# A change to a kernel

A Trainium2 kernel in Tile for eight cores. Each change is traced through the code before it is run; then its result is given, and at the end why.

## The inputs

From the reference program:

~~~python
D_MODEL = 1024
BATCH = 1
SEQ = 512
DEPTH = 2
CHUNK = 64
HEAD_DIM = 64
A_Q_HEADS = 8
A_KV_HEADS = 2
A_WINDOW_CHUNKS = 1
B_CHANNELS = 512
B_CONV = 3
C_HEADS = 8
C_BACK_CHUNKS = 8
C_REL_MAX = 256
C_REL_SIZE = CHUNK + C_REL_MAX
D_FF = 2816
FFN_CONV = 3
ROPE_THETA = 10000.0
EPS = 1e-6
NEG_INF = -1e30
N_BRANCHES = 3
A_Q = A_Q_HEADS * HEAD_DIM
A_KV = A_KV_HEADS * HEAD_DIM
C_W = C_HEADS * HEAD_DIM
SPLIT_SIZES = (A_Q, A_KV, A_KV, B_CHANNELS, B_CHANNELS, B_CHANNELS, C_W, C_W, C_W, N_BRANCHES * D_MODEL)
IN_COLS = A_Q + 2 * A_KV + 3 * B_CHANNELS + 3 * C_W + N_BRANCHES * D_MODEL
kernel_name = "chunk_causal_hybrid_gated_trunk"
_drawn_inputs = setup_float32
def setup_float32(seed: int = 0) -> dict:
    key = jax.random.key(0)
    ks = jax.random.split(key, 16)
    f32 = jnp.float32
    def nrm(k, shape, scale):
        return jax.random.normal(k, shape, f32) * scale
    return {
        "x": nrm(ks[0], (BATCH, SEQ, D_MODEL), 1.0),
        "mix_norm_g": 1.0 + nrm(ks[1], (DEPTH, D_MODEL), 0.05),
        "w_in": nrm(ks[2], (DEPTH, D_MODEL, IN_COLS), D_MODEL ** -0.5),
        "attn_sinks": nrm(ks[3], (DEPTH, A_Q_HEADS), 1.0),
        "conv_b_w": nrm(ks[4], (DEPTH, B_CONV, B_CHANNELS), B_CONV ** -0.5),
        "rel_bias": nrm(ks[5], (DEPTH, C_HEADS, C_REL_SIZE), 0.2),
        "w_o_a": nrm(ks[6], (DEPTH, A_Q, D_MODEL), A_Q ** -0.5),
        "w_o_b": nrm(ks[7], (DEPTH, B_CHANNELS, D_MODEL), B_CHANNELS ** -0.5),
        "w_o_c": nrm(ks[8], (DEPTH, C_W, D_MODEL), C_W ** -0.5),
        "w_out": nrm(ks[9], (DEPTH, D_MODEL, D_MODEL), D_MODEL ** -0.5),
        "ffn_norm_g": 1.0 + nrm(ks[10], (DEPTH, D_MODEL), 0.05),
        "w_up": nrm(ks[11], (DEPTH, D_MODEL, 2 * D_FF), D_MODEL ** -0.5),
        "ffn_conv_w": nrm(ks[12], (DEPTH, FFN_CONV, 2 * D_FF), FFN_CONV ** -0.5),
        "w_down": nrm(ks[13], (DEPTH, D_FF, D_MODEL), D_FF ** -0.5),
        "final_norm_g": 1.0 + nrm(ks[14], (D_MODEL,), 0.05),
    }
def setup_float32(seed=0):
    import zlib
    import numpy as np
    out = dict(_drawn_inputs(seed))
    spreads = {}
    factors = {'attn_sinks': 8.0, 'rel_bias': 3.185}
    for name, (base, spread) in spreads.items():
        noise = np.random.default_rng([zlib.crc32(name.encode()), seed]).standard_normal(out[name].shape)
        drawn = base * np.exp(spread * noise) if base else spread * noise
        out[name] = __import__('jax').numpy.asarray(drawn.astype(out[name].dtype))
    for name, factor in factors.items():
        out[name] = (out[name] * factor).astype(out[name].dtype)
    return out
def setup_inputs():
    return {k: jnp.asarray(v).astype(jnp.bfloat16) for k, v in setup_float32(0).items()}
~~~

## The kernel

This version passes the check below.

~~~python
import ml_dtypes
import numpy as np
import concourse.bass as bass
from concourse import mybir
BF = mybir.dt.bfloat16
F32 = mybir.dt.float32
AF = mybir.ActivationFunctionType
OP = mybir.AluOpType
AX = mybir.AxisListType
ALL8 = ("core_a", "core_b", "hbm")
G8 = [list(range(8))]
D, S, H, L = 1024, 512, 256, 2
FL = 352
EPS = 1e-6
NEG = -1e30
def input_shard_spec():
    return {
        "attn_sinks": (None, ALL8),
        "conv_b_w": (None, None, ALL8),
        "rel_bias": (None, ALL8, None),
        "w_o_a": (None, None, ALL8),
        "w_o_b": (None, None, ALL8),
        "w_o_c": (None, None, ALL8),
        "w_out": (None, None, ALL8),
        "w_down": (None, ALL8, None),
    }
def _consts():
    half = 32
    inv = 10000.0 ** (-np.arange(half, dtype=np.float32) / half)
    ang = np.arange(S, dtype=np.float32)[None, :] * inv[:, None].astype(np.float32)
    cos = np.concatenate([np.cos(ang), np.cos(ang)], 0)
    sin = np.concatenate([-np.sin(ang), np.sin(ang)], 0)
    trig = np.concatenate([cos, sin], 1).astype(ml_dtypes.bfloat16)
    ident = np.eye(128, dtype=np.float32)
    flip = ident[::-1].copy()
    perm = np.zeros((128, 64), np.float32)
    for m in range(64):
        perm[(m + 32) % 64, m] = 1.0
    mats = np.concatenate([ident, flip, perm], 1).astype(ml_dtypes.bfloat16)
    return trig, mats
def kernel(tc, ins, outs):
    nc = tc.nc
    PE, DVE, ACT, SP, POOL = nc.tensor, nc.vector, nc.scalar, nc.sync, nc.gpsimd
    trig_np, mats_np = _consts()
    trig_d = nc.inline_tensor(trig_np, name="trig_c")
    mats_d = nc.inline_tensor(mats_np, name="mats_c")
    x_in, out = ins["x"], outs[0]
    I32 = mybir.dt.int32
    with (
        tc.sbuf_pool(name="const", bufs=1) as cp,
        tc.sbuf_pool(name="wts", bufs=1) as wp,
        tc.sbuf_pool(name="act", bufs=1) as ap,
        tc.sbuf_pool(name="tmp", bufs=2) as tp,
        tc.psum_pool(name="ps", bufs=1) as pp,
        tc.tile_pool(name="dram", bufs=1, space=bass.MemoryType.DRAM) as dp_,
    ):
        chain = []
        def load(out, in_, gap=3):
            i = SP.dma_start(out=out, in_=in_)
            if gap and len(chain) >= gap:
                tc.add_manual_dep(
                    i.ins,
                    chain[-gap].ins.name,
                    mybir.DependencyInfo(mybir.DependencyClass.Sync, mybir.DependencyReason.DATA),
                    reason="pace",
                )
            chain.append(i)
        xn = [cp.tile([128, D], BF, name=f"xn{i}") for i in range(4)]
        for i in range(2):
            load(xn[i][:], x_in[0, 128 * i : 128 * i + 128, :], 0)
        pid = SP.partition_id()
        mats = cp.tile([128, 320], BF, name="mats")
        ident, flip, perm = mats[:, 0:128], mats[:, 128:256], mats[0:64, 256:320]
        trig = cp.tile([64, 2 * S], BF, name="trig")
        prm0 = cp.tile([8, 128], BF, name="prm0")
        prm1 = cp.tile([8, 128], BF, name="prm1")
        fcw = cp.tile([12, FL], BF, name="fcw")
        bcw = cp.tile([6, 64], BF, name="bcw")
        snk_b = cp.tile([128, L], BF, name="snk_b")
        tabs = cp.tile([L, 320], BF, name="tabs")
        ACT.dma_start(out=mats[:], in_=mats_d[:, :])
        ACT.dma_start(out=tabs[:], in_=ins["rel_bias"].rearrange("l o c -> (l o) c"))
        ACT.dma_start(out=prm0[:], in_=ins["mix_norm_g"][0].rearrange("(k c) -> k c", k=8))
        ACT.dma_start(out=bcw[:], in_=ins["conv_b_w"].rearrange("l t c -> (l t) c"))
        ACT.dma_start(out=snk_b[:], in_=ins["attn_sinks"].rearrange("l o -> (l o)").partition_broadcast(128))
        ACT.dma_start(out=trig[:], in_=trig_d[:, :])
        ones = cp.tile([128, 1], BF, name="ones")
        DVE.memset(ones[:], 1.0 / D)
        DVE.memset(prm1[:], 0.0)
        warm = cp.tile([128, 1], F32, name="warm")
        ACT.activation(warm[:], ones[:], AF.Exp)
        W = [{} for _ in range(L)]
        def wtile(l, name, shape):
            W[l][name] = wp.tile(shape, BF, name=f"{name}{l}")
            return W[l][name]
        def win(l):
            return ins["w_in"][l].rearrange("(k p) c -> p k c", p=128)
        def load_qk(l, gap=3):
            qk = wtile(l, "qk", [128, 8, 4, 64])
            for n, off in enumerate((0, 2304, 512, 2816)):
                c0 = off + (pid // 4) * 64 if off == 512 else off + pid * 64
                load(qk[:, :, n, :], win(l)[:, :, bass.ds(c0, 64)], gap)
        def load_v(l, gap=3):
            v = wtile(l, "v", [128, 8, 2, 64])
            for n, off in enumerate((640, 3328)):
                c0 = off + (pid // 4) * 64 if off == 640 else off + pid * 64
                load(v[:, :, n, :], win(l)[:, :, bass.ds(c0, 64)], gap)
        def load_b(l, gap=3):
            b = wtile(l, "b", [128, 8, 3, 64])
            for n, off in enumerate((768, 1280, 1792)):
                load(b[:, :, n, :], win(l)[:, :, bass.ds(off + pid * 64, 64)], gap)
        def load_g(l, gap=3):
            g = wtile(l, "g", [128, 8, 3, 128])
            for n in range(3):
                for z in range(2):
                    load(g[:, 4 * z : 4 * z + 4, n, :], win(l)[:, 4 * z : 4 * z + 4, bass.ds(3840 + 1024 * n + pid * 128, 128)], gap)
        def load_o(l, gap=3):
            ac = wtile(l, "oac", [128, 8, 128])
            load(ac[0:64], ins["w_o_a"][l].rearrange("(r p) c -> p r c", p=64), gap)
            load(ac[64:128], ins["w_o_c"][l].rearrange("(r p) c -> p r c", p=64), gap)
            b = wtile(l, "ob", [128, 8, 128])
            for z in range(2):
                load(b[64 * z : 64 * z + 64], ins["w_o_b"][l].rearrange("(r p) c -> p r c", p=64), gap)
            o = wtile(l, "out", [128, 8, 128])
            load(o[:], ins["w_out"][l].rearrange("(r p) c -> p r c", p=128), gap)
        def load_up(l, gap=3):
            u = wtile(l, "up", [128, 8, 2, FL])
            w = ins["w_up"][l].rearrange("(k p) c -> p k c", p=128)
            for kk in range(2):
                for g in range(2):
                    load(u[:, 4 * kk : 4 * kk + 4, g, :], w[:, 4 * kk : 4 * kk + 4, bass.ds(g * 2816 + pid * FL, FL)], gap)
        def load_down(l, gap=3):
            d = wtile(l, "down", [128, 3, D])
            for j in range(3):
                m = 128 if j < 2 else 96
                load(d[0:m, j, :], ins["w_down"][l, 128 * j : 128 * j + m, :], gap)
        load_qk(0, 0)
        load_v(0, 6)
        load_b(0, 5)
        for i in range(2, 4):
            load(xn[i][:], x_in[0, 128 * i : 128 * i + 128, :], 5)
        xo = cp.tile([128, 4, 128], BF, name="xo")
        load(xo[:], x_in[0].rearrange("(t p) c -> p t c", p=128)[:, :, bass.ds(pid * 128, 128)], 5)
        own = (("mix_norm_g", 1), ("ffn_norm_g", 0), ("ffn_norm_g", 1))
        for n, (nm, l) in enumerate(own):
            SP.dma_start(out=prm1[n : n + 1], in_=ins[nm][l : l + 1, bass.ds(pid * 128, 128)])
        SP.dma_start(out=prm1[3:4], in_=ins["final_norm_g"].rearrange("(o c) -> o c", o=1)[:, bass.ds(pid * 128, 128)])
        for l in range(L):
            for g in range(2):
                r = (l * 2 + g) * 3
                SP.dma_start(out=fcw[r : r + 3], in_=ins["ffn_conv_w"][l, :, bass.ds(g * 2816 + pid * FL, FL)])
        load_g(0)
        load_o(0)
        load_up(0)
        load_down(0)
        snk = cp.tile([128, L], F32, name="snk")
        nsnk = cp.tile([128, L], F32, name="nsnk")
        fr = cp.tile([L, 640], BF, name="fr")
        frd = dp_.tile([L, 640], BF, name="frd")
        gw = cp.tile([128, L, 512], BF, name="gw")
        gcol0 = cp.tile([128, 8], F32, name="gcol0")
        gcol = cp.tile([128, 8], F32, name="gcol")
        fcol = cp.tile([128, 3, 12], F32, name="fcol")
        bcol = cp.tile([128, 6], F32, name="bcol")
        fd = [cp.tile([128, 3, 6, 128], BF, name=f"fd{l}") for l in range(L)]
        bd = cp.tile([128, 6, 64], BF, name="bd")
        def mm(dt=F32):
            return pp.tile([128, 512 if dt == F32 else 1024], dt, name="mm", tag="mm", bufs=2)
        def sm(dt=F32):
            return pp.tile([128, 512 if dt == F32 else 1024], dt, name="sm", tag="sm", bufs=2)
        def yt():
            return pp.tile([128, 512], F32, name="yt", tag="y", bufs=2)
        def at():
            return pp.tile([128, 512], F32, name="at", tag="at", bufs=2)
        def params_g0():
            pt = sm(BF)
            PE.transpose(pt[:, 0:8], prm0[:], ident[0:8, 0:8])
            DVE.tensor_copy(gcol0[:], pt[:, 0:8])
        def params_a():
            DVE.memset(fr[:, 575:640], 0.0)
            DVE.tensor_scalar_mul(fr[:, 0:255], tabs[:, 319:320].to_broadcast([L, 255]), 8.0)
            DVE.tensor_scalar_mul(fr[:, 255:575], tabs[:, ::-1], 8.0)
            ACT.dma_start(out=frd[:], in_=fr[:])
            for l in range(L):
                base = frd[l : l + 1, :]
                win_ap = bass.AP(tensor=base.tensor, offset=base.offset, ap=[[1, 128], [1, 512]])
                ACT.dma_start(out=gw[:, l, :], in_=win_ap)
            POOL.memset(gw[64:128, :, 448:512], NEG)
            DVE.tensor_copy(snk[:], snk_b[:])
            DVE.tensor_scalar_mul(nsnk[:], snk_b[:], -1.0)
        def params_b():
            pt = sm(BF)
            PE.transpose(pt[64:128, 0:6], bcw[:], ident[0:6, 0:6])
            DVE.tensor_copy(bcol[64:128, :], pt[64:128, 0:6])
            for n in range(6):
                DVE.tensor_scalar_mul(bd[64:128, n, :], ident[64:128, 64:128], bcol[64:128, n : n + 1])
        def params_c():
            pt = sm(BF)
            PE.transpose(pt[:, 0:8], prm1[:], ident[0:8, 0:8])
            DVE.tensor_copy(gcol[:], pt[:, 0:8])
            pt2 = sm(BF)
            for j in range(3):
                m = 128 if j < 2 else 96
                PE.transpose(pt2[0:m, 12 * j : 12 * j + 12], fcw[:, 128 * j : 128 * j + m], ident[0:12, 0:12])
            for j in range(3):
                m = 128 if j < 2 else 96
                DVE.tensor_copy(fcol[0:m, j, :], pt2[0:m, 12 * j : 12 * j + 12])
        def params_fd(l, eng):
            for j in range(3):
                m = 128 if j < 2 else 96
                for n in range(6):
                    eng.tensor_scalar_mul(fd[l][0:m, j, n, 0:m], ident[0:m, 0:m], fcol[0:m, j, 6 * l + n : 6 * l + n + 1])
        xres = cp.tile([128, S], F32, name="xres")
        QK = [cp.tile([128, 2, S], BF, name=f"QK{l}") for l in range(L)]
        QR = [cp.tile([64, 2, S], BF, name=f"QR{l}") for l in range(L)]
        VV = [cp.tile([128, 4, 2, 64], BF, name=f"VV{l}") for l in range(L)]
        VS = [cp.tile([128, 4, 64], BF, name=f"VS{l}") for l in range(L)]
        CU = [cp.tile([128, S + 2], BF, name=f"CU{l}") for l in range(L)]
        UU = [[cp.tile([128, 2, S + 2], BF, name=f"UU{l}_{j}") for j in range(3)] for l in range(L)]
        for l in range(L):
            POOL.memset(CU[l][64:128, 0:2], 0.0)
            POOL.memset(VS[l][64:128, 0, :], 0.0)
            for j in range(3):
                POOL.memset(UU[l][j][:, :, 0:2], 0.0)
        st = [{}, {}]
        def newton(h, v, n=2):
            y0 = tp.tile([128, n], I32, name="rq_y", tag="rq_y")
            DVE.tensor_scalar(y0[:], v[:].bitcast(I32), -0.5, float(0x5F3759DF), op0=OP.mult, op1=OP.add)
            y = y0[:].bitcast(F32)
            for it in range(2):
                a = tp.tile([128, n], F32, name="rq_a", tag=f"rq_a{it}")
                b = tp.tile([128, n], F32, name="rq_b", tag=f"rq_b{it}")
                y2 = tp.tile([128, n], F32, name="rq_n", tag=f"rq_n{it}")
                DVE.tensor_tensor(a[:], y, y, op=OP.mult)
                DVE.scalar_tensor_tensor(out=b[:], in0=a[:], scalar=-0.5, in1=v[:], op0=OP.mult, op1=OP.mult)
                if it == 1:
                    rb = tp.tile([128, n], BF, name="rb", tag="rb")
                    DVE.scalar_tensor_tensor(out=rb[:], in0=b[:], scalar=1.5, in1=y, op0=OP.add, op1=OP.mult)
                    st[h]["rb"] = rb
                DVE.scalar_tensor_tensor(out=y2[:], in0=b[:], scalar=1.5, in1=y, op0=OP.add, op1=OP.mult)
                y = y2[:]
            st[h]["rs"] = y2
        def start(h):
            t = ap.tile([128, 8, H + 2], BF, name=f"hx{h}", tag=f"xg{h}")
            st[h]["x"] = t
            ss = tp.tile([128, 2], F32, name="ss0", tag="ss0")
            for z in range(2):
                i = 2 * h + z
                ps = mm(BF)
                for k in range(8):
                    PE.transpose(ps[:, 128 * k : 128 * k + 128], xn[i][:, 128 * k : 128 * k + 128], ident)
                psv = ps[:].rearrange("p (k t) -> p k t", k=8)
                gb = gcol0[:].unsqueeze(2).to_broadcast([128, 8, 128])
                DVE.tensor_tensor(t[:, :, 128 * z : 128 * z + 128], psv, gb, op=OP.mult)
                junk = tp.tile([128, D], BF, name="junk", tag="junk", bufs=1)
                ACT.activation(junk[:], xn[i][:], AF.Square, accum_out=ss[:, z : z + 1])
            v = tp.tile([128, 2], F32, name="v0", tag="v0")
            DVE.tensor_scalar(v[:], ss[:], 1.0 / D, EPS, op0=OP.mult, op1=OP.add)
            newton(h, v)
        def load_own():
            ps = mm(BF)
            for i in range(4):
                PE.transpose(ps[:, 128 * i : 128 * i + 128], xo[:, i, :], ident)
            DVE.tensor_copy(xres[:], ps[:, 0:512])
        def exchange(dst, src, stream, a2a=False):
            with tc.collective(replica_groups=G8, shared_outs=[dst], sems=1, stream=stream) as cc:
                (recv,) = cc.sems
                if a2a:
                    inc = cc.remote_dma_broadcast_einops(dst, src, remote_sem=recv, rearrange="R p S f -> S p R f")
                else:
                    inc = cc.remote_dma_broadcast_einops(dst, src, remote_sem=recv, repeat="R p f -> S p R f")
                cc.wait_inc(recv, inc, acquire=[dst])
        def xupd(l, h, px, gi):
            xh = xres[:, H * h : H * h + H]
            DVE.scalar_tensor_tensor(out=xh, in0=px[:, 0:H], scalar=0.5, in1=xh, op0=OP.mult, op1=OP.add)
            xs = ap.tile([128, H + 2], BF, name=f"xs{h}", tag=f"xs{h}")
            sq = tp.tile([128, H], BF, name="sq", tag="sq")
            ACT.activation(sq[:], xh, AF.Square)
            DVE.tensor_scalar_mul(xs[:, 0:H], xh, gcol[:, gi : gi + 1])
            for t in range(2):
                PE.matmul(px[:, H + t : H + t + 1], lhsT=sq[:, 128 * t : 128 * t + 128], rhs=ones[:], start=True, stop=True)
            DVE.tensor_scalar_add(xs[:, H : H + 2], px[:, H : H + 2], EPS / 8)
            xg = ap.tile([128, 8, H + 2], BF, name=f"xg{h}", tag=f"xg{h}")
            exchange(xg[:], xs[:], f"s{h}")
            st[h]["x"] = xg
        def rs_chain(h):
            xg = st[h]["x"]
            v = tp.tile([128, 2], F32, name="v1", tag="v0")
            DVE.reduce_sum(v[:], xg[:, :, H : H + 2].rearrange("p r t -> p t r"), axis=AX.X)
            newton(h, v)
        def rr_pe(h, sq=True):
            rb = st[h]["rb"]
            ps = sm()
            for t in range(2):
                PE.matmul(ps[:, 128 * t : 128 * t + 128], lhsT=rb[:, t : t + 1].to_broadcast([128, 128]), rhs=ident, start=True, stop=True)
            rr = ap.tile([128, 1, H], BF, name=f"rr{h}", tag=f"rr{h}")
            ACT.activation(rr[:, 0, :], ps[:, 0:H], AF.Copy)
            st[h]["rr"] = rr
            if sq:
                r2 = ap.tile([128, H], BF, name=f"r2{h}", tag=f"r2{h}")
                ACT.activation(r2[0:64], ps[0:64, 0:H], AF.Copy)
                ACT.activation(r2[64:128], ps[64:128, 0:H], AF.Square)
                st[h]["r2"] = r2
        def qk_pe(l, h):
            x, w = st[h]["x"], W[l]["qk"]
            p = st[h]["pqk"] = mm()
            for n in range(2):
                for k in range(8):
                    PE.matmul(p[:, H * n : H * n + H], lhsT=w[:, k, 2 * n : 2 * n + 2, :], rhs=x[:, k, 0:H], start=k == 0, stop=k == 7)
        def qk_ev(l, h):
            c0 = H * h
            pv = st[h]["pqk"][:].rearrange("p (n t) -> p n t", n=2)
            DVE.tensor_tensor(QK[l][:, :, c0 : c0 + H], pv, st[h]["rr"][:].to_broadcast([128, 2, H]), op=OP.mult)
        def v_pe(l, h):
            x, w = st[h]["x"], W[l]["v"]
            p = yt()
            for t in range(2):
                for k in range(8):
                    PE.matmul(p[:, 128 * t : 128 * t + 128], lhsT=x[:, k, 128 * t : 128 * t + 128], rhs=w[:, k, :, :], start=k == 0, stop=k == 7)
            rs = st[h]["rs"]
            for t in range(2):
                ACT.activation(VV[l][:, 2 * h + t, :, :], p[:, 128 * t : 128 * t + 128].rearrange("p (b c) -> p b c", b=2), AF.Copy, scale=rs[:, t : t + 1])
            i = 2 * h
            ACT.activation(VS[l][0:64, i : i + 2, :], VV[l][0:64, i : i + 2, 0, :], AF.Copy)
            j = max(i - 1, 0)
            ACT.activation(VS[l][64:128, j + 1 : i + 2, :], VV[l][64:128, j : i + 1, 0, :], AF.Copy)
        def b_pe(l, h):
            x, w = st[h]["x"], W[l]["b"]
            p = st[h]["pb"] = mm()
            for k in range(8):
                PE.matmul(p[:, 0:H], lhsT=w[:, k, 0:2, :], rhs=x[:, k, 0:H], start=k == 0, stop=k == 7)
            for k in range(8):
                PE.matmul(p[64:128, H : 2 * H], lhsT=w[:, k, 2, :], rhs=x[:, k, 0:H], start=k == 0, stop=k == 7)
        def b_ev(l, h):
            p = st[h]["pb"]
            c0 = H * h
            bc = st[h]["bc"] = ap.tile([128, H], BF, name=f"bc{h}", tag=f"bc{h}")
            DVE.tensor_tensor(bc[:], p[:, 0:H], st[h]["r2"][:], op=OP.mult)
            DVE.tensor_tensor(CU[l][64:128, 2 + c0 : 2 + c0 + H], p[64:128, H : 2 * H], bc[64:128], op=OP.mult)
        def b_conv(l, h):
            c0 = H * h
            p = st[h]["pcb"] = sm()
            for t in range(3):
                PE.matmul(p[0:64, 0:H], lhsT=bd[64:128, 3 * l + t, :], rhs=CU[l][64:128, c0 + t : c0 + t + H], start=t == 0, stop=t == 2)
            ys, bc = st[h]["ys"], st[h]["bc"]
            for z in range(2):
                DVE.tensor_tensor(ys[64 * z : 64 * z + 64, 256:384], p[0:64, 128 * z : 128 * z + 128], bc[0:64, 128 * z : 128 * z + 128], op=OP.mult)
        def rope(l, h):
            c0 = H * h
            p = sm()
            qk = QK[l][0:64, :, c0 : c0 + H]
            PE.matmul(p[0:64, :], lhsT=perm, rhs=qk, start=True, stop=True)
            cos = trig[:, c0 : c0 + H].unsqueeze(1).to_broadcast([64, 2, H])
            sin = trig[:, S + c0 : S + c0 + H].unsqueeze(1).to_broadcast([64, 2, H])
            t1 = tp.tile([64, 2, H], BF, name="t1", tag="t1")
            t2 = tp.tile([64, 2, H], BF, name="t2", tag="t2")
            DVE.tensor_tensor(t1[:], qk, cos, op=OP.mult)
            DVE.tensor_tensor(t2[:], p[0:64, :].rearrange("p (n t) -> p n t", n=2), sin, op=OP.mult)
            DVE.tensor_tensor(QR[l][:, :, c0 : c0 + H], t1[:], t2[:], op=OP.add)
        def ys_alloc(l, h):
            st[h]["ys"] = ap.tile([128, 384], BF, name=f"ys{h}", tag=f"ys{h}")
        def c_score(l, h, t):
            i = 2 * h + t
            n = 128 * (i + 1)
            s = st[h][f"sc{t}"] = at()
            PE.matmul(s[:, 0:n], lhsT=QK[l][64:128, 0, 128 * i : 128 * i + 128], rhs=QK[l][64:128, 1, 0:n], start=True, stop=False)
            PE.matmul(s[:, 0:n], lhsT=flip, rhs=gw[:, l, 512 - n : 512], start=False, stop=True)
        def c_soft(l, h, t):
            n = 128 * (2 * h + t + 1)
            s = st[h][f"sc{t}"]
            mc = tp.tile([128, 1], F32, name="mxc", tag="mxc")
            DVE.reduce_max(mc[:], s[:, 0:n], axis=AX.X)
            nmc = tp.tile([128, 1], F32, name="nmc", tag="nmc")
            DVE.tensor_scalar_mul(nmc[:], mc[:], -0.125)
            pc = st[h][f"pc{t}"] = tp.tile([128, 512], BF, name="pc", tag="pc")
            sm1 = st[h][f"smc{t}"] = tp.tile([128, 1], F32, name="sumc", tag="sumc")
            ACT.activation(pc[:, 0:n], s[:, 0:n], AF.Exp, bias=nmc[:], scale=0.125, accum_out=sm1[:])
        def c_diag(l, h, t):
            rc = tp.tile([128, 1], F32, name="rcc", tag="rcc")
            DVE.reciprocal(rc[:], st[h][f"smc{t}"][:])
            dg = st[h][f"dg{t}"] = tp.tile([128, 128], BF, name="dgc", tag="dgc")
            DVE.tensor_scalar_mul(dg[:], ident, rc[:, 0:1])
        def c_tr(l, h, t):
            i = 2 * h + t
            p = at()
            for j in range(i + 1):
                PE.matmul(p[:, 128 * j : 128 * j + 128], lhsT=st[h][f"pc{t}"][:, 128 * j : 128 * j + 128], rhs=st[h][f"dg{t}"][:], start=True, stop=True)
            pts = st[h][f"pts{t}"] = tp.tile([128, 512], BF, name="ptsc", tag="ptsc")
            n = 128 * (i + 1)
            ACT.activation(pts[:, 0:n], p[:, 0:n], AF.Copy)
        def y_alloc(h):
            st[h]["yps"] = yt()
        def c_pv(l, h, t):
            i = 2 * h + t
            for j in range(i + 1):
                PE.matmul(st[h]["yps"][64:128, 128 * t : 128 * t + 128], lhsT=VV[l][:, j, 1, :], rhs=st[h][f"pts{t}"][:, 128 * j : 128 * j + 128], start=j == 0, stop=j == i)
        def a_score(l, h):
            q, k = QR[l][:, 0, :], QR[l][:, 1, :]
            s = st[h]["sa"] = sm()
            sav = s[:, 0:256].rearrange("p (t k) -> p t k", t=2)
            for t in range(2):
                k0 = 128 * (2 * h + t)
                if k0 == 0:
                    DVE.memset(sav[0:64, 0, 64:128], NEG)
                PE.matmul(sav[0:64, t, 0:64], lhsT=q[:, k0 : k0 + 64], rhs=k[:, k0 : k0 + 64], start=True, stop=True)
                if k0 > 0:
                    PE.matmul(sav[0:64, t, 64:128], lhsT=q[:, k0 : k0 + 64], rhs=k[:, k0 - 64 : k0], start=True, stop=True)
                PE.matmul(sav[64:128, t, :], lhsT=q[:, k0 + 64 : k0 + 128], rhs=k[:, k0 : k0 + 128], start=True, stop=True)
        def a_soft(l, h):
            sav = st[h]["sa"][:, 0:256].rearrange("p (t k) -> p t k", t=2)
            mx = tp.tile([128, 2], F32, name="mxa", tag="mxa")
            DVE.reduce_max(mx[:], sav, axis=AX.X)
            nm = tp.tile([128, 2], F32, name="nma", tag="nma")
            DVE.tensor_scalar(nm[:], mx[:], -0.125, nsnk[:, l : l + 1], op0=OP.mult, op1=OP.min)
            pa = st[h]["pa"] = tp.tile([128, 2, 128], BF, name="pa", tag="pa")
            sums = tp.tile([128, 2], F32, name="sumsa", tag="sumsa")
            for t in range(2):
                ACT.activation(pa[:, t, :], sav[:, t, :], AF.Exp, bias=nm[:, t : t + 1], scale=0.125, accum_out=sums[:, t : t + 1])
            es = tp.tile([128, 2], F32, name="es", tag="es")
            ACT.activation(es[:], nm[:], AF.Exp, bias=snk[:, l : l + 1])
            st[h]["sums"], st[h]["es"] = sums, es
        def a_diag(l, h):
            sums = st[h]["sums"]
            den = tp.tile([128, 2], F32, name="dena", tag="dena")
            DVE.tensor_tensor(den[:], sums[:], st[h]["es"][:], op=OP.add)
            DVE.reciprocal(den[:], den[:])
            dg = st[h]["dga"] = tp.tile([128, 2, 128], BF, name="dga", tag="dga")
            for t in range(2):
                DVE.tensor_scalar_mul(dg[:, t, :], ident, den[:, t : t + 1])
        def a_tr(l, h):
            p = sm()
            for t in range(2):
                PE.matmul(p[:, 128 * t : 128 * t + 128], lhsT=st[h]["pa"][:, t, :], rhs=st[h]["dga"][:, t, :], start=True, stop=True)
            pts = st[h]["ptsa"] = tp.tile([128, 256], BF, name="ptsa", tag="ptsa")
            ACT.activation(pts[:], p[:, 0:256], AF.Copy)
        def a_pv(l, h):
            y, pts = st[h]["yps"], st[h]["ptsa"]
            for t in range(2):
                i = 2 * h + t
                c = 128 * t
                PE.matmul(y[0:64, c : c + 64], lhsT=VS[l][:, i, :], rhs=pts[:, c : c + 64], start=True, stop=True)
                PE.matmul(y[0:64, c + 64 : c + 128], lhsT=VV[l][:, i, 0, :], rhs=pts[:, c + 64 : c + 128], start=True, stop=True)
        def y_send(l, h):
            ys = st[h]["ys"]
            ACT.activation(ys[:, 0:256], st[h]["yps"][:, 0:256], AF.Copy)
            yg = st[h]["yg"] = ap.tile([128, 8, 384], BF, name=f"yg{h}", tag=f"yg{h}")
            exchange(yg[:], ys[:], f"s{h}")
        def gates(l, h, n0, nn):
            x, w = st[h]["x"], W[l]["g"]
            if n0 == 0:
                st[h]["tg"] = ap.tile([128, 3, H], BF, name=f"tg{h}", tag=f"tg{h}")
            gl = tp.tile([128, 2, H], BF, name="gl", tag="gl")
            p = mm()
            for n in range(n0, n0 + nn):
                c = H * (n - n0)
                for k in range(8):
                    PE.matmul(p[:, c : c + H], lhsT=w[:, k, n, :], rhs=x[:, k, 0:H], start=k == 0, stop=k == 7)
            pv = p[:, 0 : nn * H].rearrange("p (n t) -> p n t", n=nn)
            DVE.tensor_tensor(gl[:, 0:nn, :], pv, st[h]["rr"][:].to_broadcast([128, nn, H]), op=OP.mult)
            ACT.activation(st[h]["tg"][:, n0 : n0 + nn, :], gl[:, 0:nn, :], AF.Tanh, scale=0.5)
        def mix(l, h):
            yg, tg, w = st[h]["yg"], st[h]["tg"], W[l]
            b0, b1 = mm(), mm()
            for r in range(8):
                PE.matmul(b0[:, 0:256], lhsT=w["oac"][0:64, r, :], rhs=yg[0:64, r, 0:256], start=r == 0, stop=r == 7)
                PE.matmul(b1[:, 0:256], lhsT=w["oac"][64:128, r, :], rhs=yg[64:128, r, 0:256], start=r == 0, stop=r == 7)
            for r in range(8):
                PE.matmul(b0[:, 256:384], lhsT=w["ob"][0:64, r, :], rhs=yg[0:64, r, 256:384], start=r == 0, stop=r == 7)
                PE.matmul(b1[:, 256:384], lhsT=w["ob"][64:128, r, :], rhs=yg[64:128, r, 256:384], start=r == 0, stop=r == 7)
            ma = tp.tile([128, H], BF, name="ma", tag="ma")
            mb = tp.tile([128, H], BF, name="mb", tag="mb")
            mc = tp.tile([128, H], BF, name="mc", tag="mc")
            DVE.scalar_tensor_tensor(out=ma[:], in0=tg[:, 0, :], scalar=1.0, in1=b0[:, 0:256], op0=OP.add, op1=OP.mult)
            DVE.scalar_tensor_tensor(out=mc[:], in0=tg[:, 2, :], scalar=1.0, in1=b1[:, 0:256], op0=OP.add, op1=OP.mult)
            for z, b in enumerate((b0, b1)):
                DVE.scalar_tensor_tensor(out=mb[:, 128 * z : 128 * z + 128], in0=tg[:, 1, 128 * z : 128 * z + 128], scalar=1.0, in1=b[:, 256:384], op0=OP.add, op1=OP.mult)
            DVE.tensor_tensor(ma[:], ma[:], mc[:], op=OP.add)
            ms = ap.tile([128, H], BF, name=f"ms{h}", tag=f"ms{h}")
            DVE.tensor_tensor(ms[:], ma[:], mb[:], op=OP.add)
            mg = ap.tile([128, 8, H], BF, name=f"mg{h}", tag=f"mg{h}")
            exchange(mg[:], ms[:], f"s{h}")
            st[h]["mg"] = mg
        def proj_out(l, h):
            px = yt()
            for r in range(8):
                PE.matmul(px[:, 0:H], lhsT=W[l]["out"][:, r, :], rhs=st[h]["mg"][:, r, :], start=r == 0, stop=r == 7)
            xupd(l, h, px, 1 + l)
        def up_pe(l, h, j):
            m = 128 if j < 2 else 96
            x = st[h]["x"]
            pu = st[h][f"pu{j}"] = yt() if j == 2 else mm()
            for g in range(2):
                for k in range(8):
                    PE.matmul(pu[0:m, H * g : H * g + H], lhsT=W[l]["up"][:, k, g, 128 * j : 128 * j + m], rhs=x[:, k, 0:H], start=k == 0, stop=k == 7)
        def up_ev(l, h, j):
            m = 128 if j < 2 else 96
            c0 = H * h
            pv = st[h][f"pu{j}"][0:m, :].rearrange("p (g t) -> p g t", g=2)
            DVE.tensor_tensor(UU[l][j][0:m, :, 2 + c0 : 2 + c0 + H], pv, st[h]["rr"][0:m].to_broadcast([m, 2, H]), op=OP.mult)
        def conv(l, h, j):
            m = 128 if j < 2 else 96
            c0 = H * h
            p = at()
            for g in range(2):
                for t in range(3):
                    PE.matmul(p[0:m, H * g : H * g + H], lhsT=fd[l][0:m, j, 3 * g + t, 0:m], rhs=UU[l][j][0:m, g, c0 + t : c0 + t + H], start=t == 0, stop=t == 2)
            th = tp.tile([128, H], BF, name="th", tag="th")
            ACT.activation(th[0:m], p[0:m, 0:H], AF.Tanh, scale=0.5)
            vb = tp.tile([128, H], BF, name="vb", tag="vb")
            ACT.activation(vb[0:m], p[0:m, H : 2 * H], AF.Copy)
            sl = tp.tile([128, H], BF, name="sl", tag="sl")
            DVE.scalar_tensor_tensor(out=sl[0:m], in0=th[0:m], scalar=1.0, in1=p[0:m, 0:H], op0=OP.add, op1=OP.mult)
            a = st[h][f"ac{j}"] = ap.tile([128, H], BF, name=f"ac{h}{j}", tag=f"ac{h}{j}")
            DVE.tensor_tensor(a[0:m], sl[0:m], vb[0:m], op=OP.mult)
        def down(l, h):
            w = W[l]["down"]
            dp = ap.tile([128, 8, H], BF, name=f"dp{h}", tag=f"mg{h}")
            for d2 in range(4):
                pd = mm() if d2 % 2 == 0 else yt()
                for z in range(2):
                    d = 2 * d2 + z
                    for j in range(3):
                        m = 128 if j < 2 else 96
                        PE.matmul(pd[:, H * z : H * z + H], lhsT=w[0:m, j, 128 * d : 128 * d + 128], rhs=st[h][f"ac{j}"][0:m], start=j == 0, stop=j == 2)
                ACT.activation(dp[:, 2 * d2 : 2 * d2 + 2, :], pd[:].rearrange("p (z t) -> p z t", z=2), AF.Copy)
            dr = ap.tile([128, 8, H], BF, name=f"dr{h}", tag=f"yg{h}")
            exchange(dr[:], dp[:], f"s{h}", a2a=True)
            st[h]["dr"] = dr
        def down_x(l, h):
            px = yt()
            for r in range(8):
                PE.matmul(px[:, 0:H], lhsT=ident, rhs=st[h]["dr"][:, r, :], start=r == 0, stop=r == 7)
            xupd(l, h, px, 0 if l == 0 else 3)
        def final(h):
            xg = st[h]["x"]
            rs_chain(h)
            rs = st[h]["rs"]
            for t in range(2):
                i = 2 * h + t
                ps = mm(BF)
                for k in range(8):
                    PE.transpose(ps[:, 128 * k : 128 * k + 128], xg[:, k, 128 * t : 128 * t + 128], ident)
                o = tp.tile([128, D], BF, name="ob", tag="ob")
                if t == 0:
                    DVE.tensor_scalar_mul(o[:], ps[:], rs[:, t : t + 1])
                else:
                    ACT.activation(o[:], ps[:], AF.Copy, scale=rs[:, t : t + 1])
                SP.dma_start(out=out[0, 128 * i : 128 * i + 128, :], in_=o[:])
        def att_in(l, h):
            qk_pe(l, h)
            rr_pe(h)
            v_pe(l, h)
            qk_ev(l, h)
            b_pe(l, h)
        def att_soft(l, h):
            ys_alloc(l, h)
            rope(l, h)
            c_score(l, h, 0)
            c_score(l, h, 1)
            c_soft(l, h, 0)
            c_soft(l, h, 1)
            a_score(l, h)
            a_soft(l, h)
            b_ev(l, h)
            c_diag(l, h, 0)
            c_diag(l, h, 1)
            a_diag(l, h)
        def att_out(l, h):
            y_alloc(h)
            b_conv(l, h)
            c_tr(l, h, 0)
            c_tr(l, h, 1)
            a_tr(l, h)
            c_pv(l, h, 0)
            c_pv(l, h, 1)
            a_pv(l, h)
            y_send(l, h)
        params_g0()
        params_a()
        start(0)
        for l in range(L):
            if l > 0:
                rs_chain(0)
            att_in(l, 0)
            if l > 0:
                down_x(l - 1, 1)
            else:
                params_b()
                start(1)
            att_soft(l, 0)
            if l == 0:
                att_in(l, 1)
            else:
                gates(l, 0, 0, 2)
            att_out(l, 0)
            if l == 0:
                gates(l, 0, 0, 2)
            gates(l, 0, 2, 1)
            if l > 0:
                rs_chain(1)
                att_in(l, 1)
                mix(l, 0)
            att_soft(l, 1)
            gates(l, 1, 0, 2)
            gates(l, 1, 2, 1)
            if l == 0:
                load_own()
                params_c()
                params_fd(0, DVE)
                mix(l, 0)
            att_out(l, 1)
            proj_out(l, 0)
            mix(l, 1)
            if l == 0:
                load_qk(1, 2)
                load_v(1, 2)
                load_b(1, 2)
                load_g(1, 2)
                load_o(1, 2)
                load_up(1, 2)
                load_down(1, 2)
            for h in range(2):
                rs_chain(h)
                up_pe(l, h, 0)
                rr_pe(h, False)
                up_ev(l, h, 0)
                up_pe(l, h, 1)
                up_ev(l, h, 1)
                conv(l, h, 0)
                if h == 0:
                    proj_out(l, 1)
                else:
                    down_x(l, 0)
                up_pe(l, h, 2)
                up_ev(l, h, 2)
                conv(l, h, 1)
                conv(l, h, 2)
                down(l, h)
                if l == 0 and h == 0:
                    params_fd(1, DVE)
        final(0)
        down_x(L - 1, 1)
        final(1)
~~~

## The check

Each version is built for the chip and then run in the instruction-level simulator with its race detector on. The run must end, and the outputs must be finite and agree with the reference within bounds. A version can fail by a data race, a semaphore race, a deadlock, NaN or inf, wrong values, a read of memory that it has not written, or a refusal by the build. The simulator fills memory that was never written with NaN and refuses most reads of bytes that still belong to an earlier tile. Tile gives a tile its slot at its first write; tiles of one tag take their slots in the order in which the code first writes them, while other ready work may be reordered; a deadlock over slots is found when the kernel is built.

## Change 1, to the kernel above

~~~diff
--- before.py
+++ after.py
@@ -460,7 +460,7 @@
             ACT.activation(st[h]["tg"][:, n0 : n0 + nn, :], gl[:, 0:nn, :], AF.Tanh, scale=0.5)
         def mix(l, h):
             yg, tg, w = st[h]["yg"], st[h]["tg"], W[l]
-            b0, b1 = mm(), mm()
+            b0, b1 = mm(), yt()
             for r in range(8):
                 PE.matmul(b0[:, 0:256], lhsT=w["oac"][0:64, r, :], rhs=yg[0:64, r, 0:256], start=r == 0, stop=r == 7)
                 PE.matmul(b1[:, 0:256], lhsT=w["oac"][64:128, r, :], rhs=yg[64:128, r, 0:256], start=r == 0, stop=r == 7)
@@ -575,69 +575,70 @@
             c_pv(l, h, 1)
             a_pv(l, h)
             y_send(l, h)
-        params_g0()
-        params_a()
-        start(0)
-        for l in range(L):
-            if l > 0:
-                rs_chain(0)
-            att_in(l, 0)
-            if l > 0:
-                down_x(l - 1, 1)
-            else:
-                params_b()
-                start(1)
-            att_soft(l, 0)
-            if l == 0:
-                att_in(l, 1)
-            else:
-                gates(l, 0, 0, 2)
-            att_out(l, 0)
-            if l == 0:
-                gates(l, 0, 0, 2)
-            gates(l, 0, 2, 1)
-            if l > 0:
-                rs_chain(1)
-                att_in(l, 1)
-                mix(l, 0)
-            att_soft(l, 1)
-            gates(l, 1, 0, 2)
-            gates(l, 1, 2, 1)
-            if l == 0:
-                load_own()
-                params_c()
-                params_fd(0, DVE)
-                mix(l, 0)
-            att_out(l, 1)
-            proj_out(l, 0)
-            mix(l, 1)
-            if l == 0:
-                load_qk(1, 2)
-                load_v(1, 2)
-                load_b(1, 2)
-                load_g(1, 2)
-                load_o(1, 2)
-                load_up(1, 2)
-                load_down(1, 2)
-            for h in range(2):
-                rs_chain(h)
-                up_pe(l, h, 0)
-                rr_pe(h, False)
-                up_ev(l, h, 0)
-                up_pe(l, h, 1)
-                up_ev(l, h, 1)
-                conv(l, h, 0)
-                if h == 0:
-                    proj_out(l, 1)
+        with tc.manual_schedule(engines={PE.engine, DVE.engine, ACT.engine}):
+            params_g0()
+            params_a()
+            start(0)
+            for l in range(L):
+                if l > 0:
+                    rs_chain(0)
+                att_in(l, 0)
+                if l > 0:
+                    down_x(l - 1, 1)
                 else:
-                    down_x(l, 0)
-                up_pe(l, h, 2)
-                up_ev(l, h, 2)
-                conv(l, h, 1)
-                conv(l, h, 2)
-                down(l, h)
-                if l == 0 and h == 0:
-                    params_fd(1, DVE)
-        final(0)
-        down_x(L - 1, 1)
-        final(1)
+                    params_b()
+                    start(1)
+                att_soft(l, 0)
+                if l == 0:
+                    att_in(l, 1)
+                else:
+                    gates(l, 0, 0, 2)
+                att_out(l, 0)
+                if l == 0:
+                    gates(l, 0, 0, 2)
+                gates(l, 0, 2, 1)
+                if l > 0:
+                    rs_chain(1)
+                    att_in(l, 1)
+                    mix(l, 0)
+                att_soft(l, 1)
+                gates(l, 1, 0, 2)
+                gates(l, 1, 2, 1)
+                if l == 0:
+                    load_own()
+                    params_c()
+                    params_fd(0, DVE)
+                    mix(l, 0)
+                att_out(l, 1)
+                proj_out(l, 0)
+                mix(l, 1)
+                if l == 0:
+                    load_qk(1, 2)
+                    load_v(1, 2)
+                    load_b(1, 2)
+                    load_g(1, 2)
+                    load_o(1, 2)
+                    load_up(1, 2)
+                    load_down(1, 2)
+                for h in range(2):
+                    rs_chain(h)
+                    up_pe(l, h, 0)
+                    rr_pe(h, False)
+                    up_ev(l, h, 0)
+                    up_pe(l, h, 1)
+                    up_ev(l, h, 1)
+                    conv(l, h, 0)
+                    if h == 0:
+                        proj_out(l, 1)
+                    else:
+                        down_x(l, 0)
+                    up_pe(l, h, 2)
+                    up_ev(l, h, 2)
+                    conv(l, h, 1)
+                    conv(l, h, 2)
+                    down(l, h)
+                    if l == 0 and h == 0:
+                        params_fd(1, DVE)
+            final(0)
+            down_x(L - 1, 1)
+            final(1)
~~~

### Trace

1. Hunks in order.
   - Hunk 1, in `mix`: `b0, b1 = mm(), mm()` becomes `b0, b1 = mm(), yt()`. It moves `b1` from PSUM tag "mm" (bufs=2) to tag "y" (bufs=2). Shape [128, 512] F32, one bank; columns 0:384 are used.
   - Hunk 2: the whole call sequence goes under `tc.manual_schedule(engines={PE.engine, DVE.engine, ACT.engine})`. The calls and their arguments are unchanged line for line. It touches the order on three engines, and through it every rotating tag. SP and POOL are not in the set.

2. Hunk 1, legality and space. `yt()` returns `pp.tile([128, 512], F32, ... tag="y", bufs=2)`, the same bytes as `mm()`. PSUM stays at 2+2+2+2 tiles of 2 KiB, which is 8 banks. PE writes `b1[:, 0:256]` and `b1[:, 256:384]`; DVE reads the same columns, one PSUM input per instruction (`tg` is SBUF). Every read column has been written.

3. Do the row tiles of `mix` collide? `b0` contracts rows 0:64 and `b1` rows 64:128, interleaved over r. The Trainium skill's PSUM page says that different row tiles must not write one bank together. `b0` and `b1` are two live tiles, hence two banks. Within each bank the group on 0:256 ends at r=7 before the group on 256:384 opens with `start=True`, so cleared written-bits do not cut an open group.

4. Hunk 2. What does a fixed order endanger? A tile's first write may wait for a slot whose holder is read later in the same fixed order. If at every first write, walking the code in order, fewer than `bufs` tiles of that tag still have accesses ahead, code order itself is an executable schedule and no cycle exists. So each tag is walked.

5. Tag "mm", layer 0. `start(0)`: two tiles, each read by DVE at once. `att_in(0,0)`: `pqk`, read by `qk_ev` there; then `pb`, live until `b_ev` in `att_soft(0,0)`. `start(1)` comes between and needs two tiles. Is that three? The z=0 tile is consumed by `DVE.tensor_tensor(t[...], psv, gb)` before the z=1 transposes, so the count is `pb` plus one. The z=1 tile takes the slot that the z=0 tile gave back, since slots come from a free pool and not by fixed rotation. `b_ev` is not needed for it.

6. Tag "mm", onward. `att_in(0,1)` leaves `pb` of h=1 live through `att_out(0,0)` and both `gates(0,0,...)`; each gates call holds one tile, total 2. `att_soft(0,1)` frees `pb`. `load_own` one, `mix(0,0)` one. The `up_pe` tiles are each followed by `up_ev`. In `down`, each `pd` is copied by ACT at once.

7. Tag "mm", layer 1, the tight place. `att_in(1,1)` leaves `pb`, and `mix(1,0)` follows before `att_soft(1,1)` runs `b_ev`. With both of `mix`'s tiles on "mm" the count would be `pb`, `b0`, `b1` = 3 against 2. With the new line it is `pb` and `b0` = 2. This closes only because of hunk 1.

8. Tag "y" with the new tenant. Order in layer 0: `v_pe(0,0)`, `v_pe(0,1)`, `yps` of h=0 (first written in `c_pv` or `a_pv`, read in `y_send`), `b1` of `mix(0,0)`, `yps` of h=1, `px` of `proj_out(0,0)`, `b1` of `mix(0,1)`. Each is consumed inside its own call or inside `att_out`, before the next. In the feed-forward loop come `px`, `pu2`, two `pd`s. Layer 1: `v_pe(1,0)`, `px` of `down_x(0,1)`, `yps`, `v_pe(1,1)`, `b1`, `yps`. The count never exceeds 1 live plus none waiting.

9. Tags "sm" and "at". `params_c` takes `pt`, copies it, then `pt2`. `a_score` is followed directly by `a_soft`. `b_conv` reads its tile itself, then `a_tr`. In "at", `c_score` t=0 and t=1 fill both slots; `c_soft` 0 and 1 empty them before `c_tr`. Both tags stay within 2.

10. SBUF tags of `tp`. `pc`, `sumc`, `dgc` and `ptsc` each hold t=0 and t=1 until `c_tr`, `c_diag`, `c_tr` and `c_pv`. Does another `att_soft` come before the matching `att_out`? Layer 0 has only `att_in(0,1)` between; layer 1 has gates. Later, h=1's pair is separated by gates, and in layer 0 by `load_own`, `params` and `mix(0,0)` too. None uses those tags. The newton tags: what is read of one half's `rs` and `rb` is read in `att_in`, in the feed-forward loop's `rr_pe` or in `final`, before the other half's newton.

11. Tags of `ap`, one slot each. `xg0`: `proj_out(0,0)` receives a new one after `gates(0,0,2,1)`, the last reader of the old. `down_x(0,0)` comes in the h=1 trip, after `up_pe(0,0,2)`. `xg1`: `proj_out(0,1)` follows `gates(0,1,...)`, and `down_x(0,1)` follows `up_pe(0,1,2)`. Tag `yg{h}` alternates `yg`→`mix`, `dr`→`down_x`; for h=1, `down_x(0,1)` precedes `y_send(1,1)`. Tag `mg{h}` alternates `mg`→`proj_out`, `dp`→exchange. `tg0` is read by `mix(0,0)` before `gates(1,0,0,2)`. All closed.

12. Does any consumer now stand ahead of its producer? `gcol` and `xres` come from `params_c` and `load_own`, before `proj_out(0,0)`; `bd` from `params_b` before `b_conv(0,0)`; `fd[0]` before `conv(0,0,0)`; `fd[1]` after `down(0,0)`, before layer 1. On ACT, the `frd` DMA waits for DVE's `fr`, which needs `tabs`, loaded earlier on ACT. `params_c` waits for plain `SP.dma_start` loads, and the pacing in `load` depends only on earlier loads; layer-1 weights have their own names.

13. Exchanges. PE may now stall at `mix` until eight cores have sent, but each send precedes its wait in the shared order, so no core waits for a send behind its own stall. The printed lines do not show which queue issues them. Semaphore waits are still generated by the framework, and the accesses themselves are unchanged, so no unordered pair appears.

14. Weighing. No fault was met on any tag. The riskiest access is `b0` of `mix(1,0)` with `pb` of h=1 still live; `b0, b1 = mm(), yt()` closes it at two slots. The second is the z=1 tile of `start(1)`, closed by the immediate DVE read. What remains is the builder's treatment of a fixed order around collectives. The forecast is that it passes.

Verdict before the run: it passes the check (chance of passing: 85 in 100).

### Result

The version passed the check.

## Why change 1 passed

A near version deadlocked:

~~~text
concourse.bass_interp.DeadlockException: Deadlock detected!
Tile mm_1620 (needed by I-1622, InstMatmult from kernel.py::466) is waiting for a slot of tag 'mm' (without tag= or offset=, a tile's tag is its name) of pool 'ps' (bufs=2); all of that tag's slots are held by mm_1602, mm_1619.
If the tiles on a line above must be live at the same time, raise bufs= for their tag or give some of them another tag.
Core 0, ins I-1623, InstMatmult from kernel.py::465 deadlocked waiting for instruction I-1622, InstMatmult from kernel.py::466 to start in instruction I-1623
[cut]
~~~

From that version to this one:

~~~diff
--- before.py
+++ after.py
@@ -461,5 +461,5 @@
         def mix(l, h):
             yg, tg, w = st[h]["yg"], st[h]["tg"], W[l]
-            b0, b1 = mm(), mm()
+            b0, b1 = mm(), yt()
             for r in range(8):
                 PE.matmul(b0[:, 0:256], lhsT=w["oac"][0:64, r, :], rhs=yg[0:64, r, 0:256], start=r == 0, stop=r == 7)
~~~

The order of PE, DVE and ACT is now the written one, so a tile's first write must not need a slot whose release waits, directly or through another engine, for instructions behind that write. The tightest place is layer 1. `att_in(l, 1)` ends with `b_pe`, whose tile `st[h]["pb"] = mm()` is read only by `b_ev` inside `att_soft(l, 1)`. `mix(l, 0)` stands between them. With `b0, b1 = mm(), mm()` three "mm" tiles must live at once under `bufs=2`: `pb`, `b0`, `b1`.

The near version's message fits. `mm_1620`, needed by the `mix` matmul into `b1`, waits for a slot while `mm_1602` and `mm_1619` hold both; these are `pb` of half 1 and `b0`: the 16 numbers between 1602 and 1619 fit the 16 matmuls of `b_pe`, which ends `att_in(1, 1)` directly before `mix(1, 0)`. `b0` cannot be released, because its next matmul (I-1623) stands behind I-1622 on PE, and `pb` cannot, because `b_ev` is written after `mix` on DVE, whose `mix` reads wait for matmuls that stand behind I-1622.

`b0, b1 = mm(), yt()` leaves two tiles on "mm". Tag "y" has room: the `v_pe` tile of half 1 is read by ACT in `v_pe` itself, and `yps` of half 0 by `y_send`, both written before `mix`. The rule, a first write waiting for a slot, comes from the stated check and the message.

On a chip. No chip run of this version is shown, and a pass in the simulator leaves that open.

The trace in hindsight. The forecast was right, and step 7 decided it: `pb`, `b0`, `b1` make three against two slots, two with the change. The near version's message confirms that count.

Step 8 has the right count, and its layer-0 and feed-forward lists are right; its layer-1 list stops early and drops the `px` of `proj_out(1,0)`, the `b1` of `mix(1,1)` and the last `px`, of `down_x(1,1)`. All three are consumed within their calls, so one live tile remains right.

Step 13 left open which queue issues the exchanges; the wait needs none, since `cc.wait_inc` by default only declares the coming count and holds no engine, and this core's later accesses to the acquired buffer wait for it. The pass settles the builder doubt of step 14.

To carry over. When engines are pinned to written order, count for each PSUM tag the tiles whose last read is written after the next first writes, and compare with `bufs`; here a tile held from `b_pe` to `b_ev` spans `mix`.
